# A change to a kernel

A Trainium2 kernel in Tile. Each change is traced through the code before it is run; then its result is given, and at the end why.

## The inputs

From the reference program:

~~~python
D_MODEL = 1024
BATCH = 1
SEQ = 256
DEPTH = 2
CHUNK = 64
N_MEM = 256
N_BRANCH = 5
BRANCH_WIDTH = D_MODEL // 2
N_HEADS = 4
HEAD_DIM = BRANCH_WIDTH // N_HEADS
SB_BLOCK = 128
GMLP_BLOCK = 128
GM_GROUPS = 4
CONV_WIDTH = 4
ROPE_BASE = 10000.0
EPS = 1e-6
kernel_name = "hybrid_stickbreak_mlstm_gmlp_retention_block"
_first_inputs = setup_inputs
_narrow_inputs = setup_inputs
~~~

The reference program's inputs, by name, type and shape:

~~~text
x: float32 [1, 256, 1024]
mem: float32 [1, 256, 1024]
positions: int32 [1, 256]
norm_pre: float32 [2, 1024]
norm_post: float32 [2, 1024]
w_in: float32 [2, 1024, 14344]
b_igate: float32 [2, 4]
b_fgate: float32 [2, 4]
conv_q: float32 [2, 4, 512]
conv_k: float32 [2, 4, 512]
gm_ln_g: float32 [2, 512]
gm_ln_b: float32 [2, 512]
gm_ws: float32 [2, 4, 128, 128]
gm_bs: float32 [2, 4, 128]
mem_norm: float32 [2, 1024]
w_mem_kv: float32 [2, 1024, 1024]
w_up: float32 [2, 5, 512, 1024]
w_out: float32 [2, 1024, 1024]
~~~

## The kernel

This version passes the check below. Parts that the changes do not touch are left out, as marked.

~~~python
from contextlib import ExitStack
import numpy as np
import concourse.bass as bass
import concourse.tile as tile
from concourse import mybir
from concourse._compat import with_exitstack
F32 = mybir.dt.float32
F32R = mybir.dt.float32r
I32 = mybir.dt.int32
AF = mybir.ActivationFunctionType
ALU = mybir.AluOpType
AX = mybir.AxisListType
PSUM = bass.MemoryType.PSUM
L, D, T, W, H, HD = 2, 1024, 256, 512, 4, 128
# ... lines 15 to 21 stand in the diff
            ml_q=2048, ml_k=2560, ml_v=3072, ml_o=3584, ml_z=4096, ml_if=4608,
            gm_u=4616, gm_v=5128, gm_z=5640,
            rt_q=6152, rt_k=6664, rt_v=7176, rt_z=7688,
            xa_q=8200, xa_z=8712, gates=9224)
SEQ_SECT = ["ml_v", "sb_q", "sb_k", "sb_v", "sb_z", "ml_q", "ml_k", "ml_z", "ml_o",
            "rt_q", "rt_k", "rt_v", "rt_z", "xa_q", "xa_z", "gm_u", "gm_v", "gm_z"]
BR = ["sb", "ml", "rt", "xa", "gm"]
UPN = dict(sb=0, ml=1, gm=2, rt=3, xa=4)
def chunk_list(l):
    out = [("mk", l, 0), ("mk", l, 1), ("mv", l, 0), ("mv", l, 1)]
    for s in SEQ_SECT:
        for c in range(2):
            out.append(("s", l, s, c))
    for b in BR:
        for dh in range(2):
            out += [("g", l, b, dh, 0), ("g", l, b, dh, 1), ("u", l, b, dh)]
    for kp in range(4):
        out.append(("o", l, kp))
    return out
CHUNKS = [c for l in range(L) for c in chunk_list(l)]
NPLAIN = sum(not (c[0] == "s" and c[2] == "ml_v" and c[3] == 1) for c in CHUNKS)
C_ID, C_TRIN, C_NEG, C_TRIC, C_ONE, C_INV, C_RET = 0, 128, 256, 384, 512, 640, 641
NCST = C_RET + H * 384
NVEC = 16 + 32
NROW = 3 * W + 2 * H
def constants():
    c = np.zeros((128, NCST), np.float32)
    i = np.arange(128)
    c[:, C_ID:C_ID + 128] = np.eye(128)
    c[:, C_TRIN:C_TRIN + 128] = -(i[:, None] >= i[None, :]).astype(np.float32)
    c[:, C_NEG:C_NEG + 128] = -1.0
    c[:, C_TRIC:C_TRIC + 128] = (i[:, None] <= i[None, :])
    c[:, C_ONE:C_ONE + 128] = 1.0
    half = HD // 2
    c[:, C_INV] = np.power(np.float32(10000.0), -(np.arange(half, dtype=np.float32) / np.float32(half)))[i % half]
    t = np.arange(T)
    for h in range(H):
        lg = np.log(1.0 - 2.0 ** (-5.0 - h))
        dec = np.exp(lg * np.abs(t[:, None] - t[None, :])) * ((t[:, None] // 64) <= (t[None, :] // 64)) * SCALE
        o = C_RET + h * 384
        c[:, o:o + 256] = dec[0:128, :]
        c[:, o + 256:o + 384] = dec[128:256, 128:256]
    return c
@with_exitstack
def hybrid_kernel(ctx: ExitStack, tc: tile.TileContext, x, mem, wpl, wmv, pos, vec, row, post, gmw, cst, out):
    nc = tc.nc
    act, dve, pool, pe = nc.scalar, nc.vector, nc.gpsimd, nc.tensor
    cp = ctx.enter_context(tc.tile_pool(name="cp", bufs=1))
    wp = ctx.enter_context(tc.tile_pool(name="wp", bufs=3))
    bp = ctx.enter_context(tc.tile_pool(name="bp", bufs=2))
    tp = ctx.enter_context(tc.tile_pool(name="tp", bufs=3))
    pa = ctx.enter_context(tc.tile_pool(name="pa", bufs=4, space=PSUM))
    pz = ctx.enter_context(tc.tile_pool(name="pz", bufs=4, space=PSUM))
    def fview(t):
        return t.bitcast(F32)
    def rsqrt(v, n, tag):
        y = tp.tile([128, n], F32, tag=tag + "y", name=tag + "y", bufs=2)
        pool.tensor_tensor(y, v, mhalf[:, 0:n], op=ALU.pow)
        return y
    raws, halves = {}, {}
    plain_idx = {}
    n = 0
    for ci, c in enumerate(CHUNKS):
        if c[0] == "s" and c[2] == "ml_v" and c[3] == 1:
            continue
        plain_idx[ci] = n
        n += 1
    def chunk_width(ci):
        return 2048 if ci in plain_idx else 2112
    def load(h, pieces=1):
        if h >= 2 * len(CHUNKS):
            return
        ci, s = divmod(h, 2)
        w = chunk_width(ci) // 2
        r = raws[h] = wp.tile([128, w], F32, tag="raw", name="raw", bufs=NRAW)
        src = wpl[plain_idx[ci]] if ci in plain_idx else wmv[CHUNKS[ci][1]]
# ... lines 98 to 104 stand in the diff
        w = chunk_width(hi_ // 2) // 2
        hi = wp.tile([128, w], F32R, tag="whi", name="whi", bufs=3)
        lo = wp.tile([128, w], F32R, tag="wlo", name="wlo", bufs=3)
        n = w // parts
        for p in range(parts):
            c = slice(p * n, (p + 1) * n)
# ... lines 111 to 117 stand in the diff
    xn = cp.tile([128, 2, D], F32, name="xn")
    ident = cs[:, C_ID:C_ID + 128]
    tri_r = cp.tile([128, 256], F32R, name="tri_r")
    tric = cs[:, C_TRIC:C_TRIC + 128]
    ones = cs[:, C_ONE:C_ONE + 128]
    cosT = cp.tile([128, T], F32, name="cosT")
    sinT = cp.tile([128, T], F32, name="sinT")
    rbm = cp.tile([128, T], F32, name="rbm")
    rcm = cp.tile([128, 2], F32, name="rcm")
    state = {}
    mhalf = cp.tile([128, 8], F32, name="mhalf")
    pool.memset(mhalf, -0.5)
    def vcol(l, o, n=1):
        return vecs[:, l * NVEC + o:l * NVEC + o + n]
    def bcast_col(ps, cols):
        for tb in range(2):
            pe.transpose(ps[:, tb * 128:(tb + 1) * 128], cols(tb).to_broadcast([128, 128]), ident)
    def mem_squares():
        src = state["mem"]
        sq = [bp.tile([128, 4, T], F32, tag="z", name="msq", bufs=2) for _ in range(2)]
        for i in range(2):
            act.activation(sq[i], src[:, 4 * i:4 * i + 4, :], AF.Square, scale=1.0 / 32.0)
        a, b = (t[:].rearrange("p a b -> p (a b)") for t in sq)
        dve.tensor_tensor(a, a, b, op=ALU.add)
        dve.tensor_tensor(a[:, 0:512], a[:, 0:512], a[:, 512:1024], op=ALU.add)
        dve.tensor_tensor(a[:, 0:256], a[:, 0:256], a[:, 256:512], op=ALU.add)
        state["msq"] = a
    def mem_rows():
        acc = state.pop("msq")
        ps = pz.tile([128, 512], F32, tag="sm", name="psn")
        for tb in range(2):
            pe.matmul(ps[:, tb:tb + 1], acc[:, tb * 128:(tb + 1) * 128], ones[:, 0:1], start=tb == 0, stop=tb == 1,
                      skip_group_check=True)
# ... lines 151 to 156 stand in the diff
    def row_rsqrt(src, tb):
        ss = tp.tile([128, 2], F32, tag="ss", name="ss", bufs=4)
        for i in range(2):
            sq = tp.tile([128, 512], F32, tag="t2", name="sq", bufs=5)
            act.activation(sq, src(i), AF.Square, scale=1.0 / 32.0, accum_out=ss[:, i:i + 1])
        v = tp.tile([128, 1], F32, tag="rv", name="rv", bufs=4)
        dve.scalar_tensor_tensor(v, ss[:, 0:1], EPS, ss[:, 1:2], op0=ALU.add, op1=ALU.add)
        return rsqrt(v[:], 1, f"n{tb}")
    def mm_proj(ps_ap, wh, wl, xh, xl, nk, first=True, last=True, start_bank=True):
        for k in range(nk):
            st = start_bank and first and k == 0
            pe.matmul(ps_ap, wh(k), xh(k), start=st, stop=False, skip_group_check=True)
            pe.matmul(ps_ap, wh(k), xl(k), start=False, stop=False, skip_group_check=True)
            pe.matmul(ps_ap, wl(k), xh(k), start=False, stop=last and k == nk - 1, skip_group_check=True)
    def half_proj(hi_, ps, xh, xl):
        hi, lo = halves.pop(hi_)
        s = hi_ % 2
        mm_proj(ps[:, s, :], lambda k: hi[:, k * 128:(k + 1) * 128], lambda k: lo[:, k * 128:(k + 1) * 128],
                xh, xl, KB, start_bank=s == 0)
    def half_vproj(hi_, pss, xh, xl, n):
        hi, lo = halves.pop(hi_)
        s = hi_ % 2
        for tb in range(2):
            for kk in range(4):
                k = 4 * s + kk
                a = xh(k)[:, tb * 128:(tb + 1) * 128]
                b = xl(k)[:, tb * 128:(tb + 1) * 128]
                ap, st = pss[tb]
                pe.matmul(ap, a, hi[:, kk * n:(kk + 1) * n], start=st and s == 0 and kk == 0, stop=False,
                          skip_group_check=True)
                pe.matmul(ap, a, lo[:, kk * n:(kk + 1) * n], start=False, stop=False, skip_group_check=True)
                pe.matmul(ap, b, hi[:, kk * n:(kk + 1) * n], start=False, stop=s == 1 and kk == 3,
                          skip_group_check=True)
    queue = []
    count = [0]
    done = set()
    def pop(n=1):
        for _ in range(n):
            if not queue:
                return
            u = queue[0]
            if isinstance(u, tuple):
                if u[0] not in done:
                    return
                u = u[1]
            queue.pop(0)
            u()
    def drain():
        while queue:
            k = len(queue)
            pop()
            assert len(queue) < k
    def step(mm, evac=None, units=1):
        h = count[0]
        count[0] += 1
        split(h + 2)
        mm(h)
        if evac:
            evac()
        pop(units)
    def first_halves(ps, xk):
        w = [raws.pop(0), raws.pop(1)]
        for k in range(KB):
            for s in range(2):
                o = (k % 4) * 256 + s * 128
                pe.matmul(ps[:, s, :], w[k // 4][:, o:o + 128], xk(k), start=k == 0 and s == 0,
                          stop=k == KB - 1, skip_group_check=True)
        count[0] = 2
    def whole_half(h, ps, xk):
        w = raws.pop(h)
        for k in range(KB):
            pe.matmul(ps[:, h % 2, :], w[:, k * 128:(k + 1) * 128], xk(k), start=h % 2 == 0 and k == 0,
                      stop=k == KB - 1, skip_group_check=True)
    def rope_tables(posb):
        pf = tp.tile([128, T], F32, tag="t2", name="pf", bufs=5)
        act.copy(tri_r, cs[:, C_TRIN:C_TRIN + 256])
        ang = tp.tile([128, T], F32, tag="t2", name="ang", bufs=5)
        nn = tp.tile([128, T], F32, tag="t2", name="nn", bufs=5)
        dve.tensor_copy(pf, posb)
        dve.tensor_scalar(ang, pf, cs[:, C_INV:C_INV + 1], None, op0=ALU.mult)
        two_pi = 2.0 * np.pi
        magic = 12582912.0
        dve.tensor_scalar(nn, ang, 1.0 / two_pi, magic, op0=ALU.mult, op1=ALU.add)
        dve.tensor_scalar(nn, nn, -magic, None, op0=ALU.add)
        c1 = 6.25
        c2 = 17.0 / 512.0
        c3 = two_pi - c1 - c2
        for c in (c1, c2, c3):
            dve.scalar_tensor_tensor(ang, nn, -c, ang, op0=ALU.mult, op1=ALU.add)
        lim = float(np.nextafter(np.float32(np.pi), np.float32(0)))
        dve.tensor_scalar(ang, ang, lim, -lim, op0=ALU.min, op1=ALU.max)
        act.activation(sinT, ang, AF.Sin)
        act.activation(ang, ang, AF.Abs)
        hp = tp.tile([128, 1], F32, tag="hp", name="hp", bufs=1)
        dve.memset(hp, float(np.float32(np.pi / 2)))
        act.activation(cosT, ang, AF.Sin, scale=-1.0, bias=hp)
    state = {}
    def mem_load(first=False):
        t = bp.tile([128, KB + KB * T], F32, tag="merged", name="memT", bufs=1)
        state["mem"] = t[:, KB:].rearrange("p (k t) -> p k t", k=KB)
        state["mem_g"] = t[:, 0:KB]
        if first:
            return t
        nc.sync.dma_start(state["mem"], mem[:, KB:].rearrange("p (k t) -> p k t", k=KB))
    def mem_gain():
        src, gain = state["mem"], state["mem_g"]
        g = [bp.tile([128, 4, T], F32, tag=n, name="mg", bufs=2) for n in "qk"]
        state["mh"] = [bp.tile([128, 4, T], F32R, tag="yhi", name="mh", bufs=3) for _ in range(2)]
        state["ml"] = [bp.tile([128, 4, T], F32R, tag="ylo", name="ml", bufs=3) for _ in range(2)]
        for k in range(KB):
            dve.tensor_scalar(g[k // 4][:, k % 4, :], src[:, k, :], gain[:, k:k + 1], None, op0=ALU.mult)
        for k in range(KB):
            hi, lo = state["mh"][k // 4][:, k % 4, :], state["ml"][k // 4][:, k % 4, :]
            act.activation(hi, src[:, k, :], AF.Copy, scale=gain[:, k:k + 1])
            dve.tensor_tensor(lo, g[k // 4][:, k % 4, :], fview(hi), op=ALU.subtract)
        return lambda k: g[k // 4][:, k % 4, :]
    def mem_split(l):
        src = state["mem"]
        state["mh"] = [bp.tile([128, 4, T], F32R, tag="yhi", name="mh", bufs=3) for _ in range(2)]
        state["ml"] = [bp.tile([128, 4, T], F32R, tag="ylo", name="ml", bufs=3) for _ in range(2)]
        def u(i):
            for k in (2 * i, 2 * i + 1):
                hi, lo = state["mh"][k // 4][:, k % 4, :], state["ml"][k // 4][:, k % 4, :]
                act.activation(hi, src[:, k, :], AF.Copy, scale=vcol(l, 8 + k))
                dve.scalar_tensor_tensor(lo, src[:, k, :], vcol(l, 8 + k), fview(hi), op0=ALU.mult,
                                         op1=ALU.subtract)
        return [lambda i=i: u(i) for i in range(4)]
    def x_norm_units(l):
        p = {}
        def u0(tb):
            r = row_rsqrt(lambda i: xn[:, tb, i * 512:(i + 1) * 512], tb)
            if tb == 0:
                p["x"] = bp.tile([128, 2, D], F32, tag="merged", name="xr", bufs=1)
            dve.tensor_scalar(p["x"][:, tb, :], xn[:, tb, :], r, None, op0=ALU.mult)
        def u1():
            state["hh"] = cp.tile([128, KB, T], F32R, tag="hh", name="hh")
            state["hl"] = cp.tile([128, KB, T], F32R, tag="hl", name="hl")
        def u2(i):
            ps = pz.tile([128, 2, T], F32, tag="sm", name="psh")
            for j in range(2):
                for tb in range(2):
                    k = 2 * i + j
                    pe.transpose(ps[:, j, tb * 128:(tb + 1) * 128], p["x"][:, tb, k * 128:(k + 1) * 128], ident)
            for j in range(2):
                k = 2 * i + j
                hi, lo = state["hh"][:, k, :], state["hl"][:, k, :]
# ... lines 303 to 309 stand in the diff
        mv = state["mv"] = [bp.tile([128, 2, W], F32R, tag=n, name=n, bufs=1) for n in ("mvh", "mvl")]
        mk.append(bp.tile([128, H, T], F32, tag="gate", name="mk", bufs=2))
        mv.append(bp.tile([128, 2, W], F32, tag="gate", name="mv", bufs=2))
        def evac(c, ps):
            dve.tensor_tensor(mk[2][:, 2 * c:2 * c + 2, :], ps,
                              rbm[:].unsqueeze(1).to_broadcast([128, 2, T]), op=ALU.mult)
        for c in range(2):
            if l == 0:
                ps = pa.tile([128, 2, T], F32, tag="acc", name="psk")
            else:
# ... lines 320 to 352 stand in the diff
            dve.tensor_tensor(lo, a, fview(hi), op=ALU.subtract)
        return [lambda m=m, s=s: u(*(a[:, s, :] for a in state[m]))
                for m, n in (("mk", 2), ("mv", 1)) for s in (slice(0, n), slice(n, 2 * n))]
    def layer(l):
        rowb = cp.tile([128, NROW], F32, tag="rowb", name="rowb", bufs=1)
        nc.sync.dma_start(rowb, row[l:l + 1, :].to_broadcast([128, NROW]))
        gw = cp.tile([128, H, 128], F32, tag="gw", name="gw", bufs=1)
        nc.sync.dma_start(gw, gmw[l])
        lng = rowb[:, 0:W]
        lnb = rowb[:, W:2 * W]
        gbs = rowb[:, 2 * W:3 * W].rearrange("p (g q) -> p g q", g=H)
        bif = rowb[:, 3 * W:3 * W + 2 * H]
        pool.memset(gw[64:128, :, 0:64], 0.0)
        hh, hl = state["hh"], state["hl"]
        xh = lambda k: hh[:, k, :]
        xl = lambda k: hl[:, k, :]
        t = {}
        psc = {}
        def proj(c, evac):
            ps = pa.tile([128, 2, T], F32, tag="acc", name="psp")
            step(lambda h: half_proj(h, ps, xh, xl))
            step(lambda h: half_proj(h, ps, xh, xl), lambda: evac(c, ps))
        def vproj(c, evac):
            ps = pa.tile([128, 2, T], F32, tag="acc", name="psp")
            f = lambda h: half_vproj(h, [(ps[:, 0, :], True), (ps[:, 1, :], False)], xh, xl, T)
            step(f)
            step(f, lambda: evac(c, ps))
        def copy_to(name, scale=None):
            t[name] = bp.tile([128, H, T], F32, tag=name[3:], name=name, bufs=2)
            def evac(c, ps):
                if scale is None:
                    act.copy(t[name][:, 2 * c:2 * c + 2, :], ps)
                else:
                    act.activation(t[name][:, 2 * c:2 * c + 2, :], ps, AF.Copy, scale=scale)
            return evac
        def vcopy_to(name):
            t[name] = bp.tile([128, 2, W], F32, tag="v", name=name, bufs=2)
            def evac(c, ps):
                act.copy(t[name][:, :, c * T:(c + 1) * T], ps)
            return evac
        def silu_to(name):
            t[name] = bp.tile([128, H, T], F32, tag="z", name=name, bufs=2)
            def evac(c, ps):
                th = tp.tile([128, 2, T], F32, tag="t2", name="th", bufs=5)
                act.activation(th, ps, AF.Tanh, scale=0.5)
                dve.scalar_tensor_tensor(t[name][:, 2 * c:2 * c + 2, :], th, 1.0, ps, op0=ALU.add, op1=ALU.mult)
            return evac
        def y_tiles(b):
            t["y1" + b] = False
            t["yh" + b] = bp.tile([128, H, T], F32R, tag="yhi", name="yh", bufs=3)
            t["yl" + b] = bp.tile([128, H, T], F32R, tag="ylo", name="yl", bufs=3)
        def y_split(b, y, hp):
            t["y1" + b] = hp == 1
            s = slice(2 * hp, 2 * hp + 2)
            act.copy(t["yh" + b][:, s, :], y)
            dve.tensor_tensor(t["yl" + b][:, s, :], y, fview(t["yh" + b][:, s, :]), op=ALU.subtract)
        def y_from(b, ps, z, hp):
            if hp == 0:
                y_tiles(b)
            y = tp.tile([128, 2, T], F32, tag="t2", name="y", bufs=5)
            dve.tensor_tensor(y, ps, z[:, 2 * hp:2 * hp + 2, :], op=ALU.mult)
            y_split(b, y, hp)
        def diag(tl):
            return tl.rearrange("p (b q) -> p b q", b=3)[:, 0:3:2, :]
        def sb_units():
# ... lines 418 to 460 left out
            def u3(g):
                po = pz.tile([128, 2, T], F32, tag="sm", name="pso")
                v, w = t["sb_v"], wt.pop(g)
# ... lines 464 to 510 left out
        def ml_gate_units():
# ... lines 512 to 543 left out
            def m4():
                ps = pz.tile([128, 512], F32, tag="sm", name="psm")
                for tb in range(2):
                    pe.transpose(ps[:, tb * 4:tb * 4 + 4], t["M"][:, tb * 128:(tb + 1) * 128], cs[0:4, C_ID:C_ID + 4])
# ... lines 548 to 556 left out
        def ml_v_section():
# ... lines 558 to 560 left out
            def evac(c, ps):
                act.copy(v[:, :, 2 * c:2 * c + 2, 0:HD],
                         ps.rearrange("p a (h d) -> p a h d", h=2))
            vproj(0, evac)
# ... lines 565 to 575 left out
        def ml_raw(name):
            t[name] = bp.tile([128, H, T + 3], F32, tag=name[3:], name=name, bufs=2)
            pool.memset(t[name][:, :, 0:3], 0.0)
            def evac(c, ps):
                act.copy(t[name][:, 2 * c:2 * c + 2, 3:T + 3], ps)
            return evac
# ... lines 582 to 609 left out
        def ml_units():
# ... lines 611 to 636 left out
            def u2(h):
                v = t["ml_v"]
                o = natural_av(P.pop(h), v[:, 0, h, :], v[:, 1, h, :], HD + 1)
# ... lines 640 to 643 left out
        def rope_to(name):
            dst = t[name] = bp.tile([128, H, T], F32, tag=name[3:], name=name, bufs=2)
            def evac(c, ps):
                mc = tp.tile([128, 2, T], F32, tag="t2", name="mc", bufs=5)
                ms = tp.tile([128, 2, T], F32, tag="t2", name="ms", bufs=5)
                dve.tensor_tensor(mc, ps, cosT[:].unsqueeze(1).to_broadcast([128, 2, T]), op=ALU.mult)
                dve.tensor_tensor(ms, ps, sinT[:].unsqueeze(1).to_broadcast([128, 2, T]), op=ALU.mult)
                for j in range(2):
                    r = slice(64 * j, 64 * j + 64)
                    dve.tensor_tensor(dst[0:64, 2 * c + j, :], mc[r, 0, :], ms[r, 1, :], op=ALU.subtract)
                    dve.tensor_tensor(dst[64:128, 2 * c + j, :], ms[r, 0, :], mc[r, 1, :], op=ALU.add)
            return evac
        def rt_units():
# ... lines 657 to 661 left out
            def u1(h):
                ps = scores(t["rt_q"], t["rt_k"], h)
                p = tp.tile([128, 384], F32, tag="pa", name="rp", bufs=3)
                dve.tensor_tensor(p, ps[:, 0:384], cs[:, C_RET + h * 384:C_RET + (h + 1) * 384], op=ALU.mult)
                P[h] = p
            def u2(h):
                v = t["rt_v"]
                s = slice(h * 128, (h + 1) * 128)
                o = natural_av(P.pop(h), v[:, 0, s], v[:, 1, s], HD)
# ... lines 671 to 673 left out
        def xa_q_to():
            q = t["xa_q"] = [bp.tile([128, H, T], F32R, tag=g, name="xa_q", bufs=2) for g in "qk"]
            def evac(c, ps):
                hi, lo = (a[:, 2 * c:2 * c + 2, :] for a in q)
                act.activation(hi, ps, AF.Copy, scale=SCALE)
                dve.scalar_tensor_tensor(lo, ps, SCALE, fview(hi), op0=ALU.mult, op1=ALU.subtract)
            return evac
        def xa_units():
            P, PT, po = {}, {}, {}
            def u1(h):
                ps = pz.tile([128, 2, T], F32, tag="sm", name="psx")
                for tb in range(2):
                    q = [a[:, h, tb * 128:(tb + 1) * 128] for a in t["xa_q"]]
                    k = [a[:, h, :] for a in state["mk"]]
# ... lines 688 to 702 left out
            def u2(h):
                p = P.pop(h)
# ... lines 705 to 713 left out
            def u3(h):
                pt = PT.pop(h)
                if h % 2 == 0:
                    po[0] = pz.tile([128, 2, T], F32, tag="sm", name="pso")
                for mb in range(2):
                    v = [a[:, mb, h * 128:(h + 1) * 128] for a in state["mv"]]
# ... lines 720 to 733 left out
        def gm_units():
# ... lines 735 to 755 left out
            def u3(hp):
                ps = pz.tile([128, 2, T], F32, tag="sm", name="psg2")
                first = True
                for j in range(2):
                    g = 2 * hp + j
                    for nb in range(2):
                        pe.matmul(ps[:, j, nb * 128:(nb + 1) * 128], t["gm_v"][:, nb, g * 128:(g + 1) * 128],
                                  gw[:, g, :], start=first, stop=(j, nb) == (1, 1), skip_group_check=True)
                        first = False
                a = tp.tile([128, 2, T], F32, tag="t2", name="gx", bufs=5)
                for j in range(2):
                    dve.tensor_tensor(a[:, j, :].rearrange("p (n q) -> p n q", n=2),
                                      ps[:, j, :].rearrange("p (n q) -> p n q", n=2),
                                      gbs[:, 2 * hp + j, :].unsqueeze(1).to_broadcast([128, 2, 128]), op=ALU.add)
# ... lines 770 to 776 left out
        def ml_o_to():
            t["ml_zo"] = t["ml_z"]
            def evac(c, ps):
                th = tp.tile([128, 2, T], F32, tag="t2", name="th", bufs=5)
                s = slice(2 * c, 2 * c + 2)
                act.activation(th, ps, AF.Tanh, scale=0.5)
                dve.tensor_scalar(th, th, 0.5, 0.5, op0=ALU.mult, op1=ALU.add)
                dve.tensor_tensor(t["ml_z"][:, s, :], t["ml_z"][:, s, :], th, op=ALU.mult)
            return evac
        def section(f, evac):
            f(0, evac)
            f(1, evac)
        def gated(units, i, flag):
            return units[:i] + [(flag, u) for u in units[i:]]
# ... lines 791 to 793 left out
        queue.extend(mkv_split_units())
        if l == 0:
            queue.append(lambda: rope_tables(state.pop("pos")))
# ... lines 797 to 799 left out
        queue.extend(ml_gate_units() + sb_units())
        section(proj, ml_raw("ml_q"))
        section(proj, ml_raw("ml_k"))
        queue.extend(conv_units("ml_q", 16) + conv_units("ml_k", 32) + ml_units())
        section(proj, silu_to("ml_z"))
        section(proj, ml_o_to())
        while len(queue) > 17:
            pop()
# ... lines 808 to 812 left out
        queue.extend(rt_units())
# ... lines 814 to 816 left out
        xu = xa_units()
        queue.extend(xu[:4])
        section(proj, gm_u_to())
        section(vproj, gm_v_to())
        section(proj, silu_to("gm_z"))
        gu = gm_units()
        queue.extend(gated(xu[4:], 0, "sb") + gated(gu, 3, "ml"))
        merged = bp.tile([128, KB, T], F32, tag="merged", name="merged", bufs=1)
        for bi, b in enumerate(BR):
            for dh in range(2):
                gt = bp.tile([128, 4, T], F32, tag="gate", name="gate", bufs=2)
                for c in range(2):
                    proj(c, lambda c, ps: act.activation(gt[:, 2 * c:2 * c + 2, :], ps, AF.Tanh, scale=0.5))
                if dh == 0 and b in ("xa", "gm"):
                    while ("yh" + b) not in t or t["y1" + b] is False:
                        pop()
                yh, yl = t["yh" + b], t["yl" + b]
                for s in range(2):
                    ps = pa.tile([128, 2, T], F32, tag="acc", name="psu")
                    def mm(h):
                        hi, lo = halves.pop(h)
                        for j in range(2):
                            mm_proj(ps[:, j, :], lambda k: hi[:, (j * 4 + k) * 128:(j * 4 + k + 1) * 128],
                                    lambda k: lo[:, (j * 4 + k) * 128:(j * 4 + k + 1) * 128],
                                    lambda k: yh[:, k, :], lambda k: yl[:, k, :], 4, start_bank=j == 0)
                    def evac():
                        m = merged[:, 4 * dh + 2 * s:4 * dh + 2 * s + 2, :]
                        g = gt[:, 2 * s:2 * s + 2, :]
                        if bi == 0:
                            dve.scalar_tensor_tensor(m, g, 1.0, ps, op0=ALU.add, op1=ALU.mult)
                        else:
                            dve.scalar_tensor_tensor(g, g, 1.0, ps, op0=ALU.add, op1=ALU.mult)
                            dve.tensor_tensor(m, m, g, op=ALU.add)
                    step(mm, evac)
            done.add(b)
        mh = cp.tile([128, KB, T], F32R, tag="hh", name="mgh")
        mlo = cp.tile([128, KB, T], F32R, tag="hl", name="mgl")
        def msplit(i):
            s = slice(2 * i, 2 * i + 2)
            act.activation(mh[:, s, :], merged[:, s, :], AF.Copy, scale=0.25)
            dve.scalar_tensor_tensor(mlo[:, s, :], merged[:, s, :], 0.25, fview(mh[:, s, :]), op0=ALU.mult,
                                     op1=ALU.subtract)
        for i in range(4):
            msplit(i)
        drain()
        gpost = cp.tile([128, D], F32, tag="rowb", name="gpost", bufs=1)
        nc.sync.dma_start(gpost, post[l:l + 1, :].to_broadcast([128, D]))
        if l + 1 < L:
            mem_load()
            queue.extend(mem_split(l + 1))
        po = [[pa.tile([128, 512], F32, tag="acc", name=f"pout{tb}{i}") for i in range(2)] for tb in range(2)]
        def mm_out(k, hi, lo, tb, i):
            a = mh[:, k, tb * 128:(tb + 1) * 128]
            b = mlo[:, k, tb * 128:(tb + 1) * 128]
            c = slice(i * 512, (i + 1) * 512)
            pe.matmul(po[tb][i], a, hi[:, c], start=k == 0, stop=False)
            pe.matmul(po[tb][i], a, lo[:, c], start=False, stop=False)
            pe.matmul(po[tb][i], b, hi[:, c], start=False, stop=k == KB - 1)
        nl = 3 if l == L - 1 else 2
        for k in range(KB - nl):
            def mm(h):
                hi, lo = halves.pop(h)
                for tb in range(2):
                    for i in range(2):
                        mm_out(k, hi, lo, tb, i)
            step(mm)
        def mm_last(h):
# ... lines 884 to 892 stand in the diff
        drain()
        pn = {}
        def p0(tb):
            pn["r", tb] = row_rsqrt(lambda i: po[tb][i], tb)
        def p1(tb):
            for i in range(2):
                og = tp.tile([128, 512], F32, tag="t2", name="og", bufs=5)
                xs = xn[:, tb, i * 512:(i + 1) * 512]
                dve.scalar_tensor_tensor(og, po[tb][i], pn["r", tb], gpost[:, i * 512:(i + 1) * 512], op0=ALU.mult,
                                         op1=ALU.mult)
                dve.tensor_tensor(xs, xs, og, op=ALU.add)
        def tail():
            c = [slice(i * 512, (i + 1) * 512) for i in range(2)]
            og = [[tp.tile([128, 512], F32, tag="t2", name="og", bufs=5) for _ in range(2)] for _ in range(2)]
            ss = tp.tile([128, 4], F32, tag="ss4", name="ss4", bufs=1)
            v = tp.tile([128, 4], F32, tag="rv4", name="rv4", bufs=1)
            xs = lambda tb, i: xn[:, tb, c[i]]
            r = [None, None]
            def last(tb, i, queue):
                dve.scalar_tensor_tensor(xs(tb, i), og[tb][i], r[tb], xs(tb, i), op0=ALU.mult, op1=ALU.add)
                queue.dma_start(out[:, tb, c[i]], xs(tb, i))
            def square(tb, i):
                j = 2 * tb + i
                sq = tp.tile([128, 512], F32, tag="t2", name="sq", bufs=5)
                act.activation(sq, po[tb][i], AF.Square, scale=1.0 / 32.0, accum_out=ss[:, j:j + 1])
            def gain(tb, i):
                dve.tensor_tensor(og[tb][i], po[tb][i], gpost[:, c[i]], op=ALU.mult)
            def root(tb):
                dve.scalar_tensor_tensor(v[:, tb:tb + 1], ss[:, 2 * tb:2 * tb + 1], EPS, ss[:, 2 * tb + 1:2 * tb + 2],
                                         op0=ALU.add, op1=ALU.add)
                r[tb] = rsqrt(v[:, tb:tb + 1], 1, f"n{tb}")
            for i in range(2):
                square(0, i)
                gain(0, i)
            root(0)
            square(1, 0)
            last(0, 0, nc.sync)
            last(0, 1, nc.sync)
            gain(1, 0)
            square(1, 1)
            root(1)
            gain(1, 1)
            last(1, 0, nc.scalar)
            last(1, 1, nc.sync)
        if l == L - 1:
            E = mybir.EngineType
            with tc.manual_schedule(engines={E.SP, E.Activation, E.DVE, E.Pool}):
                tail()
        else:
            queue.extend([lambda f=f, tb=tb: f(tb) for tb in range(2) for f in (p0, p1)])
    with tc.manual_schedule(engines={mybir.EngineType.SP}):
        warm = tp.tile([128, 1], F32, tag="hp", name="warm", bufs=1)
        pool.memset(warm, 0.0)
        wm = tp.tile([128, 384], F32, tag="pa", name="wm", bufs=3)
        pool.memset(wm, 0.0)
# ... lines 948 to 954 stand in the diff
            nc.scalar.dma_start(m[:, a:b], mem[:, a:b])
        act.activation(warm, warm, AF.Exp)
        for h in range(4):
# ... lines 958 to 974 stand in the diff
            if l + 1 < L:
                queue.extend(x_norm_units(l + 1))
                mkv(l + 1, [3, 3, 2, 1, 2, 2, 0, 0])
                drain()
        drain()
TCARGS = dict(schedule_with_timeline_sim=True)
_INS = ["x", "mem", "wpl", "wmv", "pos", "vec", "row", "post", "gmw", "cst"]
def layout(inp):
    f = np.float32
    a = {k: np.asarray(v) for k, v in inp.items()}
    def tr(z):
        return np.ascontiguousarray(z[0].T.reshape(KB, 128, T).transpose(1, 0, 2))
    def nat(z):
        return np.ascontiguousarray(z[0].reshape(2, 128, D).transpose(1, 0, 2))
    def proj(w, cols):
        return w[:, cols].reshape(KB, 128, 2, 128).transpose(1, 2, 0, 3).reshape(128, 2048)
    def vproj(w, cols):
        return w[:, cols].reshape(KB, 128, len(cols)).transpose(1, 0, 2).reshape(128, KB * len(cols))
    wpl = np.empty((NPLAIN, 128, 2048), f)
    wmv = np.empty((L, 128, 2112), f)
    n = 0
    for c in CHUNKS:
        kind, l = c[0], c[1]
        w_in = a["w_in"][l]
        if kind == "mk" and c[1:] == (0, 0):
            v = vproj(a["w_mem_kv"][l], np.arange(256))
        elif kind == "mk":
            v = proj(a["w_mem_kv"][l], np.arange(256) + 256 * c[2])
        elif kind == "mv":
            v = vproj(a["w_mem_kv"][l], np.arange(256) + W + 256 * c[2])
        elif kind == "s":
            cols = SECT[c[2]] + 256 * c[3] + np.arange(256)
            if c[2] == "ml_v" and c[3] == 1:
                wmv[l] = vproj(w_in, np.concatenate([cols, SECT["ml_if"] + np.arange(8)]))
                continue
            if c[2].endswith("_v"):
                v = vproj(w_in, cols)
            else:
                if c[2] in ("rt_q", "rt_k"):
                    cols = cols.reshape(2, 2, 64).transpose(1, 0, 2).reshape(256)
                v = proj(w_in, cols)
        elif kind == "g":
            v = proj(w_in, SECT["gates"] + UPN[c[2]] * D + 512 * c[3] + 256 * c[4] + np.arange(256))
        elif kind == "u":
            w = a["w_up"][l, UPN[c[2]]][:, 512 * c[3]:512 * c[3] + 512]
            v = w.reshape(4, 128, 4, 128).transpose(1, 2, 0, 3).reshape(128, 2048)
        else:
            w = a["w_out"][l][256 * c[2]:256 * c[2] + 256]
            v = w.reshape(2, 128, D).transpose(1, 0, 2).reshape(128, 2048)
        wpl[n] = v
        n += 1
    vec = np.empty((128, L, NVEC), f)
    row = np.empty((L, NROW), f)
    for l in range(L):
        for o, name in ((0, "norm_pre"), (8, "mem_norm")):
            vec[:, l, o:o + 8] = a[name][l].reshape(KB, 128).T
        for o, name in ((16, "conv_q"), (32, "conv_k")):
            vec[:, l, o:o + 16] = a[name][l].reshape(4, H, 128).transpose(2, 1, 0).reshape(128, 16)
        row[l] = np.concatenate([a["gm_ln_g"][l], a["gm_ln_b"][l], a["gm_bs"][l].reshape(-1),
                                 a["b_igate"][l], a["b_fgate"][l]])
    mem = np.empty((128, KB + KB * T), f)
    mem[:, :KB] = a["mem_norm"][0].reshape(KB, 128).T
    mem[:, KB:] = tr(a["mem"]).reshape(128, KB * T)
    return dict(x=nat(a["x"]), mem=mem, wpl=wpl, wmv=wmv, pos=np.ascontiguousarray(a["positions"]),
                vec=np.ascontiguousarray(vec.reshape(128, L * NVEC)), row=row,
                post=np.ascontiguousarray(a["norm_post"]),
                gmw=np.ascontiguousarray(a["gm_ws"].transpose(0, 3, 1, 2)), cst=constants())
# ... lines 1042 to 1048 stand in the diff
        arr = lay[name]
        arrays[f"in_{name}_dram"] = arr
        args.append(nc.dram_tensor(f"in_{name}_dram", arr.shape, mybir.dt.from_np(arr.dtype),
                                   kind="ExternalInput").ap())
    args.append(nc.dram_tensor("out_0_dram", (128, 2, D), F32, kind="ExternalOutput").ap())
    with tile.TileContext(nc, schedule_with_timeline_sim=True) as tc:
        hybrid_kernel(tc, *args)
    r = run(nc, [arrays], core_ids=[0])
    o = np.asarray(r.results[0]["out_0_dram"])
    return np.ascontiguousarray(o.transpose(1, 0, 2)).reshape(1, T, D)
~~~

## The check

Each version is built for the chip and then run in the instruction-level simulator with its race detector on. The run must end, and the outputs must be finite and agree with the reference within bounds. A version can fail by a data race, a semaphore race, a deadlock, NaN or inf, wrong values, a read of memory that it has not written, or a refusal by the build. The simulator fills memory that was never written with NaN and refuses most reads of bytes that still belong to an earlier tile. Tile gives a tile its slot at its first write; tiles of one tag take their slots in the order in which the code first writes them, while other ready work may be reordered; a deadlock over slots is found when the kernel is built. The race detector takes semaphore waits and drains, with what follows from them, as order. Queue order serves between TensorE's matmuls and transposes, except in the row-tile case below; on another engine it does not order a compute instruction's write after an earlier compute instruction's read, whatever the distance. It also counts as data races, when nothing orders them, two engines on one PSUM bank and 32-partition quadrant, reads included; two matmuls from different row tiles of one tiling mode into one bank and quadrant; and two Pool instructions in which different Q7 cores both read or both write the same 16 partitions, the cores being counted from each operand's start partition. A wait on an engine's compute instruction covers its earlier compute instructions. Most reads of SBUF or PSUM bytes last written under another tensor's name are refused, padding included.

## Change 1, to the kernel above

~~~diff
--- before.py
+++ after.py
@@ -15,7 +15,7 @@
 KB = D // 128
 NBR = 5
 EPS = 1e-6
-NRAW = 4
+NRAW = 7
 NSH = 1
 SCALE = HD ** -0.5
 SECT = dict(sb_q=0, sb_k=512, sb_v=1024, sb_z=1536,
@@ -98,7 +98,7 @@
         n = w // pieces
         return [lambda p=p: nc.sync.dma_start(r[:, p * n:(p + 1) * n], src[:, s * w + p * n:s * w + (p + 1) * n])
                 for p in range(pieces)]
-    def split(hi_, parts=1, reload=True):
+    def split(hi_, parts=1):
         if hi_ >= 2 * len(CHUNKS):
             return
         r = raws.pop(hi_)
@@ -111,7 +111,7 @@
             act.copy(hi[:, c], r[:, c])
             dve.tensor_tensor(lo[:, c], r[:, c], fview(hi[:, c]), op=ALU.subtract)
         halves[hi_] = (hi, lo)
-        for f in (load(hi_ + NRAW) if reload else None) or ():
+        for f in load(hi_ + NRAW) or ():
             f()
     cs = cp.tile([128, NCST], F32, name="cs")
     vecs = cp.tile([128, L * NVEC], F32, name="vecs")
@@ -151,6 +151,7 @@
         v = tp.tile([128, 2], F32, tag="nv", name="nv", bufs=2)
         dve.tensor_scalar(v, ps[:, 0:2], EPS, None, op0=ALU.add)
         pool.tensor_tensor(rcm, v, mhalf[:, 0:2], op=ALU.pow)
+    def mem_cols():
         pb = pz.tile([128, 512], F32, tag="sm", name="psb")
         bcast_col(pb, lambda tb: rcm[:, tb:tb + 1])
         act.copy(rbm, pb[:, 0:T])
@@ -303,7 +304,7 @@
                 act.activation(hi, ps[:, j, :], AF.Copy, scale=vcol(l, k))
                 dve.scalar_tensor_tensor(lo, ps[:, j, :], vcol(l, k), fview(hi), op0=ALU.mult, op1=ALU.subtract)
         return [lambda: u0(0), lambda: u0(1), u1] + [lambda i=i: u2(i) for i in range(4)]
-    def mkv(l, units, others=None):
+    def mkv(l, units):
         mh = lambda k: state["mh"][k // 4][:, k % 4, :]
         ml = lambda k: state["ml"][k // 4][:, k % 4, :]
         mk = state["mk"] = [bp.tile([128, H, T], F32R, tag=n, name=n, bufs=1) for n in ("mkh", "mkl")]
@@ -320,33 +321,30 @@
                 ps = pz.tile([128, 2, T], F32, tag="sm", name="psk")
             if l == 0 and c == 0:
                 first_halves(ps, state["mg"])
-                for f in others():
-                    f()
-                split(3, reload=False)
+                for h in (0, 1):
+                    for f in load(h + NRAW):
+                        f()
+                split(3)
                 late = [lambda ps=ps: evac(0, ps)]
                 continue
             for s in range(2):
                 if l == 0 and s == 0:
                     step(lambda h: whole_half(h, ps, state["mg"]), mem_squares, units.pop(0))
-                    for f in load(6) + load(7):
+                    for f in load(2 + NRAW):
                         f()
-                    nc.sync.dma_start(state["pos"], pos.to_broadcast([128, T]))
-                    nc.sync.dma_start(cs[:, C_RET:NCST], cst[:, C_RET:NCST])
                     continue
                 step(lambda h: half_proj(h, ps, mh, ml), (lambda: evac(c, ps)) if s and l else None, units.pop(0))
             if l == 0:
-                for f in late:
-                    f()
-                evac(c, ps)
+                state["mk_evac"] = late + [lambda c=c, ps=ps: evac(c, ps)]
         for c in range(2):
             ps = pa.tile([128, 2, T], F32, tag="acc", name="psv")
             for s in range(2):
-                def evac():
+                def vevac():
                     a = mv[2][:, :, c * T:(c + 1) * T]
                     for tb in range(2):
                         act.activation(a[:, tb, :], ps[:, tb, :], AF.Copy, scale=rcm[:, tb:tb + 1])
                 step(lambda h: half_vproj(h, [(ps[:, 0, :], True), (ps[:, 1, :], False)], mh, ml, T),
-                     evac if s else None, units.pop(0))
+                     vevac if s else None, units.pop(0))
     def mkv_split_units():
         def u(hi, lo, a):
             act.copy(hi, a)
@@ -884,9 +882,10 @@
             w = [halves.pop(h - nl + 1 + j) for j in range(nl)]
             with tc.manual_schedule(engines={mybir.EngineType.PE}):
                 for tb in range(2):
-                    for i in range(2):
-                        for j in range(nl):
-                            mm_out(KB - nl + j, *w[j], tb, i)
+                    for js in (range(nl - 1), range(nl - 1, nl)) if tb == 0 else (range(nl),):
+                        for i in range(2):
+                            for j in js:
+                                mm_out(KB - nl + j, *w[j], tb, i)
         for _ in range(nl - 1):
             step(lambda h: None)
         step(mm_last)
@@ -948,7 +947,7 @@
         pw = pz.tile([128, 512], F32, tag="sm", name="pw")
         for _ in range(5):
             pe.matmul(pw[:, 0:256], wm[:, 0:128], wm[:, 128:384], start=True, stop=True)
-        first = [load(0, 2), load(1, 2), load(2), load(3)]
+        first = [load(0, 2), load(1, 2)] + [load(h) for h in range(2, NRAW)]
         m = mem_load(True)
         cut = [0] + [KB + 2 * i * T for i in range(1, 5)]
         for a, b in zip(cut, cut[1:]):
@@ -958,17 +957,22 @@
             for f in first[h]:
                 f()
         nc.sync.dma_start(vecs, vec)
+        first[4][0]()
+        nc.sync.dma_start(cs[:, 0:C_RET], cst[:, 0:C_RET])
+        nc.sync.dma_start(xn[:, 0, :], x[:, 0, :])
+        first[5][0]()
+        nc.sync.dma_start(xn[:, 1, :], x[:, 1, :])
+        first[6][0]()
         state["mg"] = mem_gain()
         queue.append(mem_rows)
-        queue.extend(x_norm_units(0))
+        xu = x_norm_units(0)
+        queue.extend(xu[:2] + [mem_cols, lambda: [f() for f in state.pop("mk_evac")]] + xu[2:])
         posb = state["pos"] = tp.tile([128, T], I32, tag="sa", name="posb", bufs=2)
-        def others():
-            yield from load(4)
-            yield lambda: nc.sync.dma_start(cs[:, 0:C_RET], cst[:, 0:C_RET])
-            yield lambda: nc.sync.dma_start(xn[:, 0, :], x[:, 0, :])
-            yield from load(5)
-            yield lambda: nc.sync.dma_start(xn[:, 1, :], x[:, 1, :])
-        mkv(0, [1, 1, 2, 1, 2, 1], others)
+        def late():
+            nc.sync.dma_start(posb, pos.to_broadcast([128, T]))
+            nc.sync.dma_start(cs[:, C_RET:NCST], cst[:, C_RET:NCST])
+        queue.insert(6, late)
+        mkv(0, [1, 1, 2, 1, 2, 2])
         drain()
         for l in range(L):
             layer(l)
@@ -1042,7 +1046,7 @@
 def kernel(**inputs):
     import concourse.bacc as bacc
     from concourse.bass_utils import run_bass_kernel_spmd as run
-    nc = bacc.Bacc("TRN2", target_bir_lowering=False, num_devices=1)
+    nc = bacc.Bacc("TRN2", target_bir_lowering=False, num_devices=1, dynamic_dma_scratch_size=2048)
     lay = layout(inputs)
     arrays, args = {}, []
     for name in _INS:
~~~

### Trace

1. The diff in order.
 - `NRAW` 4 to 7: tag "raw" gets seven slots.
 - `split` always reloads `hi_ + NRAW`.
 - `mem_rows` is cut after `rcm`; `mem_cols` makes `pb` (tag "sm") and `rbm`.
 - `mkv` drops `others`. It loads 7, 8 and 9 explicitly, defers the layer-0 mk evacuations to `state["mk_evac"]`, and renames the mv one `vevac`.
 - `mm_last` reorders matmuls for tb 0.
 - The start block issues loads 0 to 6, `cs` and `xn` itself. The queue gains `mem_cols`, the evacuations and `late`.
 - `dynamic_dma_scratch_size=2048`.

2. Space. The widest raw tile has 1056 fp32 elements, 4224 bytes, so three more slots add 12672 bytes per partition. The scratch was 16 KiB by default, according to the Trainium skill's SBUF page. At 2048 bytes it frees 14336, so the net is 1664 bytes freed. Is that scratch needed? The page calls it the SWDGE descriptor ring carveout. Every printed DMA starts on `nc.sync` or `nc.scalar`, which are HWDGE; `pool` is printed only with memset and tensor_tensor. The parts left out could only matter if they issue a Pool DMA, and none is indicated. The space therefore does not grow.

3. Is each half loaded once, before its use? `first` builds 0 to 6: pieces of 0 to 3 run in `for h in range(4)`, and `first[4][0]()`, `first[5][0]()`, `first[6][0]()` run the single-piece lists. Then `first_halves` pops raws 0 and 1 and `mkv` loads 7 and 8; `split(3)` pops 3 and loads 10. Step h=2 runs `split(4)`, loading 11, then `whole_half` pops 2, then `load(2 + NRAW)` is 9. Step h=3 runs `split(5)`, loading 12, and consumes half 3. A middle trip, h=20, splits 22 and loads 29. At the end `load` returns None beyond `2 * len(CHUNKS)`, and `or ()` covers that. No index is missing or doubled.

4. Can the slot order 7, 8, 10, 11, 9, 12 deadlock? Releases come from raw 0 and 1 (`first_halves`), 3 (`split(3)`), 4 (`split(4)`), 2 (`whole_half`) and 5 (`split(5)`). Each load has a release earlier in the code, in exactly that sequence. If slots rotated strictly, 10 would wait on raw 2, read by `whole_half`, a TensorE read that needs only raw 2 and `mg`; neither needs load 10. SP is ordered by hand, but nothing SP issues after load 10 feeds that matmul. "whi" has three slots: halves 3, 4 and 5 take them, and half 6 waits for `half_proj(3)`, already emitted. No cycle.

5. The queue, by hand. `xu[:2]` is u0(0), u0(1), so the list is mem_rows, u0(0), u0(1), mem_cols, mk_evac, u1, u2(0..3); `insert(6, late)` puts `late` between u1 and u2(0). Units are 1, 1, 2, 1, 2, 2.
 - h=2: `mem_squares`, then mem_rows. `state["msq"]` exists.
 - h=3: u0(0); afterwards `state["mk_evac"]` is set.
 - h=4: u0(1), mem_cols.
 - h=5: `vevac` runs first and reads `rcm`, written in mem_rows at h=2; then mk_evac reads `rbm`, written at h=4.
 - h=6: u1, late. h=7: u2(0), u2(1). `drain()` takes the other two.
 The `state.pop("mk_evac")` comes after its assignment, and no write of `rbm` or `rcm` is late.

6. Could the deferred lambdas call the wrong function? In `mkv` both `late` and the new lambda look up `evac` at call time. The mv evacuator used to rebind that name with no parameters; the rename to `vevac` leaves `evac(c, ps)` bound. `c` and `ps` are held as defaults, so c=0 and c=1 reach the right halves of `mk[2]`. `vevac` itself reads `ps` and `c` late, but it runs within its own step.

7. PSUM. Tag "acc" has four slots. Layer 0 now holds psk0, psk1, psv0 and psv1: exactly four. The fifth "acc" tile is in `layer(0)`, emitted after mk_evac has read the first two. Is there a cycle through `pb`? It takes a "sm" slot; earlier "sm" tiles pw and psn have finished readers or writers before it, and the bank is not shared with "acc". The PSUM banks total eight as before. This closes on the emission order.

8. Tag "merged" has one slot. `memT` is read by `mem_gain` and by `mem_squares` at h=2; `xr` is first written in u0(0) at h=3. Every memT reader is earlier in code, and the layer-0 matmuls read `mg`, `mh` and `ml`, which are other tiles. Tag "gate": `mv[2]` is now first written before `mk[2]`, but the two slots hold both.

9. The moved DMAs. `ones` and `ident` come from `cs[:, 0:C_RET]`, issued before `mem_gain`. `xn` halves are issued before u0. `late` writes `posb` and `cs[:, C_RET:NCST]`; `rope_tables` is queued in `layer(0)`, later, and the C_RET columns are read in `rt_units`, later still. The closure finds `posb` because `posb = state["pos"] = ...`-style assignment precedes the call; literally the line reads `posb = state["pos"] = tp.tile(...)`. SP order puts `late` after loads whose slots free without it.

10. Layer 1: `mkv(l + 1, [3, 3, 2, 1, 2, 2, 0, 0])` fits the two-argument signature and consumes eight steps; `evac` runs when `s and l`. SP is in hand order there too, and each deeper prefetch (h+9) waits only on earlier splits, so `mem_load` and `gpost` are not blocked by something emitted after them.

11. `mm_last`. For nl=3, tb 0: i=0 takes k 5, 6, i=1 takes 5, 6, then both take k=7 with `stop`. tb 1 runs 5, 6, 7 for each i. The four `po` tiles have separate banks, and `start` occurred only at k=0, so no bits are cleared by interleaving. Each k enters once per bank; the sums are complete.

12. Weighing. Nothing traced leads to a failure. The riskiest new access is mk_evac reading psk0, psk1 and `rbm` three steps late; it closes on `xu[:2] + [mem_cols, lambda: ...]`, which places the `rbm` writer first, and on the four "acc" slots. The remaining doubt is the reduced scratch, where SBUF is presumably near full. The forecast is a pass.

Verdict before the run: it passes the check (chance of passing: 85 in 100).

### Result

The version passed the check.

## Why change 1 passed

A near version read memory that it had not written, or went out of bounds:

~~~text
RuntimeError: Attempt to read data for sbuf tensor rbm_79 (id: 12) accessed memory that's uninitialized
~~~

From that version to this one:

~~~diff
--- before.py
+++ after.py
@@ -336,16 +336,14 @@
                 step(lambda h: half_proj(h, ps, mh, ml), (lambda: evac(c, ps)) if s and l else None, units.pop(0))
             if l == 0:
-                for f in late:
-                    f()
-                evac(c, ps)
+                state["mk_evac"] = late + [lambda c=c, ps=ps: evac(c, ps)]
         for c in range(2):
             ps = pa.tile([128, 2, T], F32, tag="acc", name="psv")
             for s in range(2):
-                def evac():
+                def vevac():
                     a = mv[2][:, :, c * T:(c + 1) * T]
                     for tb in range(2):
                         act.activation(a[:, tb, :], ps[:, tb, :], AF.Copy, scale=rcm[:, tb:tb + 1])
                 step(lambda h: half_vproj(h, [(ps[:, 0, :], True), (ps[:, 1, :], False)], mh, ml, T),
-                     evac if s else None, units.pop(0))
+                     vevac if s else None, units.pop(0))
     def mkv_split_units():
         def u(hi, lo, a):
@@ -969,11 +967,11 @@
         queue.append(mem_rows)
         xu = x_norm_units(0)
-        queue.extend(xu[:2] + [mem_cols] + xu[2:])
+        queue.extend(xu[:2] + [mem_cols, lambda: [f() for f in state.pop("mk_evac")]] + xu[2:])
         posb = state["pos"] = tp.tile([128, T], I32, tag="sa", name="posb", bufs=2)
         def late():
             nc.sync.dma_start(posb, pos.to_broadcast([128, T]))
             nc.sync.dma_start(cs[:, C_RET:NCST], cst[:, C_RET:NCST])
-        queue.insert(5, late)
-        mkv(0, [1, 1, 2, 1, 2, 1])
+        queue.insert(6, late)
+        mkv(0, [1, 1, 2, 1, 2, 2])
         drain()
         for l in range(L):
~~~

The easiest break was `rbm`. The change moves its writer, `act.copy(rbm, pb[:, 0:T])`, out of `mem_rows` into `mem_cols`, queued behind both `u0` units. With units `[1, 1, 2, ...]`, step 2 pops `mem_rows`, step 3 `u0(0)`, and step 4 `u0(1)` and `mem_cols`.

The near version still ran `for f in late: f()` and `evac(c, ps)` straight after step 3, so the multiply by `rbm` was emitted before anything had written it. The message names `rbm_79` as uninitialized, which fits those lines.

Here `state["mk_evac"] = late + [...]` stores both evacuations, and the queue entry after `mem_cols` runs them in step 5. Tile then sees the write of `rbm` before the read and orders the pair.

Two supports hold the deferral. `vevac` leaves the name `evac` bound to the two-parameter function that the stored lambdas look up at call time. Through step 5 the four "acc" slots hold `psk` twice and the first `psv`; the second `psv` is first written in step 6 and takes the fourth.

The deciding rule comes from the message and the stated check: most reads of bytes never written are refused, this one included. The order of writer and reader comes from the code.

The trace in hindsight. Step 5 decided it: it ran the queue by hand and put the `rbm` write at h=4 and `mk_evac` at h=5. Step 6 closed the name capture and step 7 the four "acc" slots.

One false step: step 12 says the evacuations read "three steps late". They formerly ran after step h=3 and now run in step h=5, so two steps late.

Step 2 rests on left-out lines for the absence of a Pool DMA, and takes the scratch argument as bytes per partition; its 12672, 14336 and 1664 recount correctly. The pass settles that the build found space and that the reload order 7, 8, 10, 11, 9, 12 does not deadlock; a chip run is not run.

To carry over. When a change moves a tile's writer into a later unit of a queue, pop the queue by hand with the unit counts and check that every reader is emitted after it, and that deferred lambdas still resolve to the intended function.
